# A change to a kernel

A Trainium2 kernel in Tile. Each change is traced through the code before it is run; then its result is given, and at the end why.

## The inputs

From the reference program:

~~~python
D_MODEL = 1024
BATCH = 1
SEQ = 256
DEPTH = 2
GRID_W = 64
CTX_LEN = 256
N_Q_HEADS = 8
N_KV_HEADS = 2
HEAD_DIM = 128
ATTN_WIDTH = N_Q_HEADS * HEAD_DIM
KV_WIDTH = N_KV_HEADS * HEAD_DIM
ROPE_AXIS_DIM = HEAD_DIM // 2
ROPE_THETA = 10000.0
Q_BLOCK = 128
SGU_GROUPS = 8
SGU_WIDTH = 512
SGU_CHUNK = 128
FOURIER_GROUPS = 4
FOURIER_WIDTH = 512
N_BRANCHES = 3
FFN_HIDDEN = -(-8 * D_MODEL // (3 * 256)) * 256
Q_END = ATTN_WIDTH
K_END = Q_END + KV_WIDTH
V_END = K_END + KV_WIDTH
SGU_END = V_END + 2 * SGU_WIDTH
FOURIER_END = SGU_END + FOURIER_WIDTH
IN_WIDTH = FOURIER_END + N_BRANCHES * D_MODEL
DEEPNORM_ALPHA = (2 * DEPTH) ** 0.25
DEEPNORM_BETA = (8 * DEPTH) ** -0.25
LN_EPS = 1e-6
RMS_EPS = 1e-6
kernel_name = 'hybrid_gated_attn_gmlp_fourier_dit_block'
_drawn_inputs = setup_inputs
def setup_inputs(seed: int = 0) -> dict:
    key = jax.random.key(seed)
    ks = jax.random.split(key, 24)
    f32 = jnp.float32
    L, D = DEPTH, D_MODEL
    def nrm(k, shape, scale):
        return jax.random.normal(k, shape, f32) * scale
    return {
        'x': nrm(ks[0], (BATCH, SEQ, D), 1.0),
        'c': nrm(ks[1], (BATCH, D), 1.0),
        'ctx': nrm(ks[2], (BATCH, CTX_LEN, D), 1.0),
        'c_ctx': nrm(ks[3], (D,), 1.0),
        'w_ada': nrm(ks[4], (L, D, 6 * D), D ** -0.5),
        'b_ada': nrm(ks[5], (L, 6 * D), 0.01),
        'w_in': nrm(ks[6], (L, D, IN_WIDTH), D ** -0.5),
        'q_gain': 1.0 + nrm(ks[7], (L, HEAD_DIM), 0.02),
        'k_gain': 1.0 + nrm(ks[8], (L, HEAD_DIM), 0.02),
        'sgu_ln_g': 1.0 + nrm(ks[9], (L, SGU_WIDTH), 0.02),
        'sgu_ln_b': nrm(ks[10], (L, SGU_WIDTH), 0.02),
        'w_spatial': nrm(ks[11], (L, SGU_GROUPS, SGU_CHUNK, SGU_CHUNK), SGU_CHUNK ** -0.5),
        'b_spatial': 1.0 + nrm(ks[12], (L, SGU_GROUPS, SGU_CHUNK), 0.02),
        'w_br_attn': nrm(ks[13], (L, ATTN_WIDTH, D), ATTN_WIDTH ** -0.5),
        'w_br_sgu': nrm(ks[14], (L, SGU_WIDTH, D), SGU_WIDTH ** -0.5),
        'w_br_fourier': nrm(ks[15], (L, FOURIER_WIDTH, D), FOURIER_WIDTH ** -0.5),
        'w_out': nrm(ks[16], (L, D, D), D ** -0.5 * DEEPNORM_BETA),
        'ln1_g': 1.0 + nrm(ks[17], (L, D), 0.02),
        'ln1_b': nrm(ks[18], (L, D), 0.02),
        'w_up': nrm(ks[19], (L, D, 2 * FFN_HIDDEN), D ** -0.5),
        'w_down': nrm(ks[20], (L, FFN_HIDDEN, D), FFN_HIDDEN ** -0.5 * DEEPNORM_BETA),
        'ln2_g': 1.0 + nrm(ks[21], (L, D), 0.02),
        'ln2_b': nrm(ks[22], (L, D), 0.02),
    }
def setup_inputs(seed=0):
    import zlib
    import numpy as np
    out = dict(_drawn_inputs(seed))
    spreads = {}
    factors = {'ctx': 5.416,
     'b_ada': 5.879,
     'q_gain': 22.561,
     'k_gain': 23.517,
     'sgu_ln_g': 23.731,
     'sgu_ln_b': 25.307,
     'b_spatial': 25.374}
    for name, (base, spread) in spreads.items():
        noise = np.random.default_rng([zlib.crc32(name.encode()), seed]).standard_normal(out[name].shape)
        drawn = base * np.exp(spread * noise) if base else spread * noise
        out[name] = __import__('jax').numpy.asarray(drawn.astype(out[name].dtype))
    for name, factor in factors.items():
        out[name] = (out[name] * factor).astype(out[name].dtype)
    return out
~~~

## The kernel

This version passes the check below. Parts that the changes do not touch are left out, as marked.

~~~python
import heapq
from contextlib import ExitStack
import numpy as np
import concourse.bass as bass
import concourse.tile as tile
from concourse import mybir
from concourse.masks import make_identity
F32 = mybir.dt.float32
F32R = mybir.dt.float32r
BF16 = mybir.dt.bfloat16
AF = mybir.ActivationFunctionType
ALU = mybir.AluOpType
AX = mybir.AxisListType
PSUM = bass.MemoryType.PSUM
DRAM = bass.MemoryType.DRAM
D = 1024
KD = 8
DEPTH = 2
SEQ = 256
HD = 128
NQ = 8
NKV = 2
SGW = 512
FH = 2816
KF = FH // 128
ALPHA = float((2 * DEPTH) ** 0.25)
EPS = 1e-6
SCALE = float(HD ** -0.5)
GELU_C = float(np.sqrt(2.0 / np.pi))
GELU_A = 0.044715
AHEAD = 2
BLOCKS = ["kq a q1 v u f", "q0 q1 v k a u f"]
RATE = [0.38, 0.5]
CLASSES = {"A": 34, "raw": 8, "whi": 3, "wlo": 3, "s": 6, "st": 64, "bank": 8, "const": 0, "dram": 0}
class View:
    def __init__(self, tile, idx, steps):
        self.tile, self.idx, self.steps = tile, idx, steps
    @property
    def shape(self):
        return [128] + list(self.idx.shape[1:])
    def _then(self, idx, *step):
        return View(self.tile, idx, self.steps + (step,))
    def __getitem__(self, key):
        return self._then(self.idx[key], "__getitem__", key)
    def bitcast(self, dt):
        return self._then(self.idx, "bitcast", dt)
    def unsqueeze(self, axis):
        return self._then(np.expand_dims(self.idx, axis), "unsqueeze", axis)
    def to_broadcast(self, shape):
        return self._then(np.broadcast_to(self.idx, [1] + list(shape[1:])), "to_broadcast", shape)
    def split(self, d):
        return self._then(self.idx.reshape(1, -1, d), "rearrange", "p (h d) -> p h d", d)
    def flat(self):
        return self._then(self.idx.reshape(1, -1), "rearrange", "p h d -> p (h d)", None)
    def columns(self):
        return self._then(self.idx.reshape(1, -1, 128)[:, :, 0], "rearrange", "o (j p) -> p (o j)", None, 128)
    def real(self):
        a = self.tile.ap
        for what, arg, *more in self.steps:
            if what == "rearrange":
                sizes = dict(zip("dp", more))
                a = a.rearrange(arg, **{k: n for k, n in sizes.items() if n})
            else:
                a = getattr(a, what)(arg)
        return a
    def span(self):
        return int(self.idx.min()), int(self.idx.max())
class TileRef(View):
    def __init__(self, cls, shape, dt, name):
        super().__init__(self, np.arange(int(np.prod(shape[1:]))).reshape([1] + list(shape[1:])), ())
        self.cls, self.full, self.dt, self.name = cls, list(shape), dt, name
        self.ap = None
        self.before, self.reads, self.writes = [], [], []
        self.first = self.last = None
class Engine:
    def __init__(self, plan, name):
        self._plan, self._name = plan, name
    def __getattr__(self, method):
        return lambda *a, **k: self._plan.add(self._name, method, a, k)
class Plan:
    ENGINES = ("tensor", "vector", "scalar", "gpsimd", "sync")
    LATENCY = {"tensor": 0.2, "vector": 0.15, "scalar": 0.14, "gpsimd": 0.1, "sync": 2.2}
    def __init__(self, classes):
        self.classes = classes
        self.ops = []
        for e in self.ENGINES:
            setattr(self, e, Engine(self, e))
    def tile(self, cls, shape, dt, name):
        return TileRef(cls, shape, dt, name)
    def add(self, eng, method, args, kw):
        outs = [kw["out"] if "out" in kw else args[0]]
        if kw.get("accum_out") is not None:
            outs.append(kw["accum_out"])
        every = [a for a in (*args, *kw.values()) if isinstance(a, View)]
        ins = [a for a in every if not any(a is o for o in outs)]
        outs = [o for o in outs if isinstance(o, View)]
        self.ops.append((eng, method, args, kw, outs, ins, self.cost(eng, method, args, kw, outs, ins)))
    def cost(self, eng, method, args, kw, outs, ins):
        src = ins[0] if ins else outs[0]
        n = max(v.idx.size for v in (outs[0:1] or ins[0:1]))
        if eng == "tensor":
            if method == "transpose":
                return 0.109
            if kw["rhs"].tile.dt == F32R:
                return max(n, 256) * 0.4434e-3 + 0.0045
            return max(4 * n / 2400, 0.214)
        if eng == "scalar":
            c = src.idx.size / 1200 + (0.05 if src.tile.cls == "bank" else 0.093)
            c += 0.18 if isinstance(kw.get("scale"), View) else 0
            return c + (0.093 if kw.get("accum_out") is not None else 0)
        if eng == "vector":
            n = max(v.idx.size for v in (*outs[:1], *ins))
            wide = [v for v in ins if v.idx.size > 8]
            fast = (method in ("tensor_scalar", "tensor_copy") and len(wide) == 1
                    and wide[0].tile.cls != "bank")
            return n / (1920 if fast else 960) + 0.07
        if eng == "gpsimd":
            return n / 440 + 0.1 if n > 64 else 0.4 + 0.19 * max(0, n - 1)
        return max(0.35, 128 * n * 4 / 400e3)
    @staticmethod
    def shares(eng, ins):
        return eng == "gpsimd" or eng == "vector" and sum(v.tile.cls not in ("bank", "dram") for v in ins) >= 2
    def place(self):
        for i, (_, _, _, _, outs, ins, _) in enumerate(self.ops):
            for v in (*outs, *ins):
                t = v.tile
# ... lines 127 to 129 left out
        free = {c: list(range(n)) for c, n in self.classes.items() if n}
        held = {}
        self.deps = []
        for i, (_, _, _, _, outs, ins, _) in enumerate(self.ops):
            deps = set()
            tiles = {id(v.tile): v.tile for v in (*outs, *ins)}.values()
            for t in tiles:
                if t.first == i and t.cls in free:
                    if not free[t.cls]:
                        raise RuntimeError(f"no {t.cls} slot for {t.name}: {sorted(o.name for k, o in held.items() if k[0] == t.cls)}")
                    t.slot = free[t.cls].pop(0)
                    old = held.get((t.cls, t.slot, "old"))
                    if old is not None:
                        t.before = [j for j, _, _ in old.reads + old.writes]
                    held[t.cls, t.slot] = t
            for v in ins:
                a, b = v.span()
# ... lines 147 to 158 left out
            for v in ins:
                if v.tile.cls != "const" or v.tile.name != "idn":
                    v.tile.reads.append((i, *v.span()))
            deps.discard(i)
            self.deps.append(deps)
            for t in tiles:
                if t.last == i and t.cls in free:
                    free[t.cls].append(t.slot)
                    held[t.cls, t.slot, "old"] = held.pop((t.cls, t.slot))
    def order(self):
        n = len(self.ops)
        users = [[] for _ in range(n)]
        waits = [len(d) for d in self.deps]
        for i, d in enumerate(self.deps):
            for j in d:
# ... lines 174 to 225 left out
    def emit(self, nc, pools):
        self.place()
        for i in self.order():
            eng, method, args, kw, outs, ins, _ = self.ops[i]
            for v in (*outs, *ins):
                t = v.tile
                if t.ap is None:
                    tag = f"{t.cls}{t.slot}" if t.cls in self.classes and self.classes[t.cls] else t.name
                    t.ap = pools[t.cls].tile(t.full, t.dt, name=t.name, tag=tag)
            real = lambda a: a.real() if isinstance(a, View) else a
            getattr(getattr(nc, eng), method)(*map(real, args), **{k: real(a) for k, a in kw.items()})
class HL:
    def __init__(self, hi, lo):
        self.hi, self.lo = hi, lo
    def cols(self, a, b):
        return HL(self.hi[:, a:b], self.lo[:, a:b])
class Builder:
    def __init__(self, plan, io):
        self.nc, self.io = plan, io
        self.half = None
        self.ada_queue = []
        self.gate_rows = {}
        self.bg = []
        self.rate = 0.0
        self.credit = 0.0
    def a_tile(self, shape, dt, name):
        return self.nc.tile("A", shape, dt, name)
    def s_tile(self, shape, name, dt=F32):
        return self.nc.tile("s", shape, dt, name)
    def st(self, shape, name):
        return self.nc.tile("st", shape, F32, name)
    def bank(self, tag, shape, name):
        return self.nc.tile("bank", shape, F32, name)
    def const(self, shape, name):
        return self.nc.tile("const", shape, F32, name)
# ... lines 261 to 274 left out
    def tick(self):
        self.credit += self.rate
        while self.credit >= 1.0:
            self.credit -= 1.0
            self.bg_step()
    def bg_step(self):
        while self.bg:
            try:
                next(self.bg[0])
                return True
            except StopIteration:
                self.bg.pop(0)
        return False
    def bg_drain(self):
        while self.bg_step():
            pass
        self.credit = 0.0
    def load_w(self, src, shape, resident=False):
        nc = self.nc
        raw = self.nc.tile("raw", shape, F32, "raw")
        nc.sync.dma_start(raw, src)
        if resident:
            hi = self.a_tile(shape, F32R, "rhi")
            lo = self.a_tile(shape, F32R, "rlo")
        else:
            hi = self.nc.tile("whi", shape, F32R, "whi")
            lo = self.nc.tile("wlo", shape, F32R, "wlo")
        nc.scalar.activation(hi, raw, AF.Copy)
        nc.vector.tensor_tensor(lo, raw, hi.bitcast(F32), op=ALU.subtract)
        return hi, lo
    def row_bc(self, src, n, name):
        t = self.a_tile([128, n], F32, name)
        self.nc.sync.dma_start(t, src.to_broadcast([128, n]))
        return t
    def const_hl(self, src, shape, name):
        raw = self.nc.tile("raw", [128] + shape, F32, "rawc")
        self.nc.sync.dma_start(raw, src)
        t = self.a_tile([128, 2] + shape, F32R, name)
        d = HL(t[:, 0], t[:, 1])
        self.split_sbuf(d, raw)
        return d, t
    def mm3(self, out, pairs, tick=False):
        n = len(pairs)
        for i, (l, r) in enumerate(pairs):
            self.mm3_step(out, l, r, i == 0, i == n - 1)
            if tick:
                self.tick()
    def mm3_step(self, out, l, r, first, last):
        mm = self.nc.tensor.matmul
        mm(out, lhsT=l.hi, rhs=r.hi, start=first, stop=False)
        mm(out, lhsT=l.hi, rhs=r.lo, start=False, stop=False)
        mm(out, lhsT=l.lo, rhs=r.hi, start=False, stop=last)
    def split_psum(self, dst, src):
        self.nc.scalar.activation(dst.hi, src, AF.Copy)
        self.nc.vector.tensor_tensor(dst.lo, src, dst.hi.bitcast(F32), op=ALU.subtract)
    split_sbuf = split_psum
    def rpow(self, src, n, name):
        r = self.st([128, n], name)
        self.nc.gpsimd.tensor_tensor(r, src, self.mhalf[:, 0:n], op=ALU.pow)
        return r
    def ln_stats(self, x, width, eps):
        nc = self.nc
        nchunk = width // 512
        st = self.st([128, nchunk, 6], f"bst{nchunk}")
        for i in range(nchunk):
            nc.vector.bn_stats(st[:, i], x[:, i * 512:(i + 1) * 512])
        mv = self.st([128, 2], "mv")
        nc.vector.bn_aggr(mv, st)
        ve = self.st([128, 1], "ve")
        nc.vector.tensor_scalar(ve, mv[:, 1:2], eps, None, op0=ALU.add)
        rs = self.rpow(ve, 1, "rstd")
        return mv[:, 0:1], rs
    def sum_stats(self, x, sm, tag):
        nc = self.nc
        nm = self.st([128, 1], "nm" + tag)
        nc.vector.tensor_scalar(nm, sm, -1.0 / D, None, op0=ALU.mult)
        ss = self.st([128, 1], "ss" + tag)
        nc.scalar.activation(self.junk["a"], x, AF.Square, bias=nm, accum_out=ss)
        nc.vector.tensor_scalar(ss, ss, 1.0 / D, EPS, op0=ALU.mult, op1=ALU.add)
        return nm, self.rpow(ss, 1, "rs" + tag)
    def setup(self):
        nc, io = self.nc, self.io
        self.idn = nc.tile("const", [128, 128], F32, "idn")
        self.junk = {e: nc.tile("const", [128, D], BF16, "junk" + e) for e in "va"}
        self.mhalf = self.const([128, 8], "mhalf")
        nc.gpsimd.memset(self.mhalf, -0.5)
        self.ccol = self.const([128, KD, 2], "ccol")
        nc.sync.dma_start(self.ccol, io["c_col"])
        self.crow = [nc.tile("A", [1, D], F32, f"crow{s}") for s in range(2)]
        for s in range(2):
            nc.sync.dma_start(self.crow[s], io["c_row"][s:s + 1, :])
        self.ones = nc.tile("const", [1, 128], F32, "ones")
        nc.gpsimd.memset(self.ones, 1.0)
        self.bada = self.const([128, DEPTH, 48], "bada")
        nc.sync.dma_start(self.bada, io["b_ada"])
    def silu_setup(self):
        nc, io = self.nc, self.io
        self.silc = self.const([128, KD, 2], "silc")
        th = self.st([128, KD, 2], "th16")
        nc.scalar.activation(th, self.ccol, AF.Tanh, scale=0.5)
        nc.vector.scalar_tensor_tensor(self.silc, th, 1.0, self.ccol, op0=ALU.add, op1=ALU.mult)
        nc.vector.tensor_scalar(self.silc, self.silc, 0.5, None, op0=ALU.mult)
        self.silb = []
        self.mod = {}
        for l in range(DEPTH):
            for s in range(2):
                self.mod[l, s] = self.const([128, 48], f"mod{l}{s}")
    def silu_rows(self, s):
        nc = self.nc
        cb = self.const([128, D], f"silb{s}")
        for h in range(2):
            p = self.bank("at", [128, 512], "cbp")
            nc.tensor.matmul(p, lhsT=self.ones, rhs=self.crow[s][:, h * 512:(h + 1) * 512], start=True, stop=True)
            t2 = self.s_tile([128, 512], "thb")
            nc.scalar.activation(t2, p, AF.Tanh, scale=0.5)
            nc.vector.scalar_tensor_tensor(cb[:, h * 512:(h + 1) * 512], t2, 1.0, p, op0=ALU.add, op1=ALU.mult)
        self.silb.append(cb)
    def ada_tile(self, l, j, streams, raw=None):
        nc = self.nc
        if raw is None:
            raw = self.nc.tile("raw", [128, D], F32, "raw")
            nc.sync.dma_start(raw, self.io["w_ada_t"][l, j])
        for s in streams:
            nc.vector.scalar_tensor_tensor(self.junk["v"], raw, 0.5, self.silb[s], op0=ALU.mult, op1=ALU.mult,
                                           accum_out=self.mod[l, s][:, j:j + 1])
    def ada_fin(self, l, g, s):
        nc = self.nc
        m = self.mod[l, s][:, g * 8:(g + 1) * 8]
        b = self.bada[:, l, g * 8:(g + 1) * 8]
        if g in (1, 4):
            nc.vector.scalar_tensor_tensor(m, m, 1.0, b, op0=ALU.add, op1=ALU.add)
        elif g in (2, 5):
            nc.vector.tensor_tensor(m, m, b, op=ALU.add)
            nc.vector.tensor_scalar(m, m, 0.5, None, op0=ALU.mult)
            d = nc.tile("dram", [1, D], F32, f"gate{l}{g}{s}")
            nc.sync.dma_start(d.columns(), m)
            self.gate_rows[l, g, s] = d
        else:
            nc.vector.tensor_tensor(m, m, b, op=ALU.add)
    def ada_enqueue(self, l, g, streams):
        for j in range(8):
            self.ada_queue.append(lambda j=j: self.ada_tile(l, g * 8 + j, streams))
        def fin():
            for s in streams:
                self.ada_fin(l, g, s)
        self.ada_queue.append(fin)
    def ada_step(self, n=1):
        for _ in range(n):
            if self.ada_queue:
                self.ada_queue.pop(0)()
    def normalise(self, x, xn, sm=None):
        nc = self.nc
        nb = self.st([128, 1], "nb_n")
        if sm is None:
            mu, rs = self.ln_stats(x, D, EPS)
            nc.vector.scalar_tensor_tensor(nb, mu, -1.0, rs, op0=ALU.mult, op1=ALU.mult)
        else:
            nm, rs = self.sum_stats(x, sm, "n")
            nc.vector.tensor_tensor(nb, nm, rs, op=ALU.mult)
        nc.scalar.activation(xn, x, AF.Identity, scale=rs, bias=nb)
    def mod_feature(self, xns, f, l, g, s, dst, p=None):
        nc = self.nc
        n = 128 * len(xns)
        p = p or self.bank("tr", [128, n], "trp")
        for i, xn in enumerate(xns):
            nc.tensor.transpose(p[:, i * 128:(i + 1) * 128], xn[:, f * 128:(f + 1) * 128], self.idn)
        m = self.mod[l, s]
        sh, sc = m[:, g * 8 + f:g * 8 + f + 1], m[:, (g + 1) * 8 + f:(g + 1) * 8 + f + 1]
        a = self.s_tile([128, n], "moda")
        nc.scalar.activation(a, p, AF.Identity, scale=sc, bias=sh)
        nc.vector.tensor_copy(dst.hi, a)
        nc.vector.tensor_tensor(dst.lo, a, dst.hi.bitcast(F32), op=ALU.subtract)
    def z_block(self, l, b, toks, evac, resident=None):
        self.z_blocks(l, [(b, toks, evac)], W=resident)
    def load_z(self, l, b, c, resident=False):
        return self.load_w(self.io["w_in_tok"][l, b, c], [128, 2, 512], resident=resident)
    def z_blocks(self, l, parts, pre=None, W=None, keep=None, early=None):
        banks = [[self.bank("mm", [128, 512], "zp") for _ in toks] for _, toks, _ in parts]
        held = []
        if pre:
            pre(0)
        for c in range(4):
            w = []
            for b, _, _ in parts:
                if W:
                    p = W[c]
                elif early and (b, c) in early:
                    p = early[b, c]
                else:
                    p = self.load_z(l, b, c, b == keep)
                w.append(p)
                if b == keep:
                    held.append(p)
            every = [(p, i) for p, (_, toks, _) in enumerate(parts) for i in range(len(toks))]
            order = [(kk, p, i) for kk in range(2) for p, i in every]
            if c == 3:
                order = [(kk, p, i) for p, i in every for kk in range(2)]
            done = -1
            for kk, p, i in order:
                k = 2 * c + kk
                if pre and kk > done:
                    done = kk
                    if k + 1 < KD:
                        pre(k + 1)
                _, toks, evac = parts[p]
                hi, lo = w[p]
                self.mm3_step(banks[p][i], toks[i](k), HL(hi[:, kk], lo[:, kk]), k == 0, k == KD - 1)
                if k == KD - 1:
                    evac(i, banks[p][i])
                self.tick()
        return held
    def rope_tables(self, l):
        nc, io = self.nc, self.io
        g = self.const([128, 2, 128], f"qkg{l}")
        for i in range(2):
            nc.sync.dma_start(g[:, i], io["qk_gain"][l, i:i + 1, :].to_broadcast([128, HD]))
        cs = self.s_tile([128, 2, 2, 128], "ropecs")
        nc.sync.dma_start(cs, io["rope"])
        T = self.a_tile([128, 2, 2, 2, 128], F32, "ropeT")
        for i in range(2):
            for a in range(2):
                nc.vector.tensor_tensor(T[:, i, a], cs[:, a], g[:, i:i + 1, :].to_broadcast([128, 2, 128]), op=ALU.mult)
        return g, T
    def qk_gain_rope(self, src, nh, dst, which, stream, idx):
        nc = self.nc
        g, T = self.rope
# ... lines 501 to 512 left out
    def rms(self, src, nh, name):
        nc = self.nc
        ss = self.st([128, nh], "rmsss")
        for h in range(nh):
            nc.scalar.activation(self.junk["a"][:, 0:128], src[:, h * 128:(h + 1) * 128], AF.Square, accum_out=ss[:, h:h + 1])
        nc.vector.tensor_scalar(ss, ss, 1.0 / HD, EPS, op0=ALU.mult, op1=ALU.add)
        return self.rpow(ss, nh, name)
    def gelu2(self, src, dst):
        nc = self.nc
        sq = self.s_tile([128, 512], "gsq")
        nc.scalar.activation(sq, src, AF.Square, scale=float(np.sqrt(GELU_A)))
        nc.vector.scalar_tensor_tensor(sq, sq, 1.0, src, op0=ALU.add, op1=ALU.mult)
        nc.scalar.activation(sq, sq, AF.Tanh, scale=GELU_C)
        nc.vector.scalar_tensor_tensor(dst, sq, 1.0, src, op0=ALU.add, op1=ALU.mult)
    def attention(self, A, head, stream):
        nc = self.nc
        kvh = head // (NQ // NKV)
        nk = 4 if stream == 0 else 2
        k0 = 4 - nk
        V, N = A["V"], A["N"]
# ... lines 533 to 586 left out
    def heads_to_feature(self, toks, n, dst, off=0):
        nc = self.nc
        N = len(toks) * 128
        for h in range(n):
            tp = self.bank("tr", [128, N], "thp")
            for i, q in enumerate(toks):
                nc.tensor.transpose(tp[:, i * 128:(i + 1) * 128], q[:, h * 128:(h + 1) * 128], self.idn)
            self.split_psum(dst[off + h], tp)
    def spatial(self, l, streams, v2, u2, gT, wsp, bsp, own):
        nc = self.nc
        for s in streams:
            for half in range(2):
                b = self.bank("at", [128, 4, 2, 64], "sgp")
                for gi in range(4):
                    g = half * 4 + gi
                    nc.tensor.matmul(b[:, gi], lhsT=wsp[:, g], rhs=v2[s][:, :, g * 64:(g + 1) * 64], start=True, stop=True)
                for gi in range(4):
                    g = half * 4 + gi
# ... lines 605 to 607 left out
            for f in range(4):
                tp = self.bank("tr", [128, 256], "sgt")
                for i in range(2):
                    nc.tensor.transpose(tp[:, i * 128:(i + 1) * 128], u2[s][:, i, f * 128:(f + 1) * 128], self.idn)
                d = gT[f].cols(s * 256, s * 256 + 256)
                nc.scalar.activation(d.hi, tp, AF.Copy, scale=0.5)
                nc.vector.scalar_tensor_tensor(d.lo, tp, 0.5, d.hi.bitcast(F32), op0=ALU.mult, op1=ALU.subtract)
                if f % 2:
                    yield
    def fourier(self, N, streams, ft, fT, fTt, dt, dc, own):
# ... lines 618 to 621 left out
        for s in streams:
            for gp in range(2):
                b = self.bank("at", [128, 2, 256], "fop")
                for gi in range(2):
                    g = gp * 2 + gi
                    self.mm3(b[:, gi], [(ft[2 * s + i].cols(g * 128, g * 128 + 128), HL(dt.hi[:, i], dt.lo[:, i])) for i in range(2)])
                A = self.a_tile([128, 2, 2, 256], F32R, "foa")
                self.split_psum(HL(A[:, 0], A[:, 1]), b)
                yield
                pcb = self.bank("at", [128, 2, 130], "fpc")
                self.mm3(pcb, [(HL(dc.hi[:, 0], dc.lo[:, 0]), HL(A[:, 0, :, 0:130], A[:, 1, :, 0:130]))])
                psb = self.bank("tr", [128, 2, 128], "fps")
                self.mm3(psb, [(HL(dc.hi[:, 1], dc.lo[:, 1]), HL(A[:, 0, :, 128:256], A[:, 1, :, 128:256]))])
                sn = self.s_tile([128, 2, 128], "fos")
                nc.scalar.activation(sn, psb, AF.Copy)
                y = self.s_tile([128, 2, 256], "foy")
                nc.vector.tensor_copy(y[:, :, 0:129:128], pcb[:, :, 0:129:128])
# ... lines 639 to 643 left out
    def gates(self, l, j, hT, N, out, own):
        for b in range(3):
            hi, lo = self.load_w(self.io["w_gate"][l, j, b], [128, KD, 128])
            p = self.bank("mm", [128, N], "gp")
            self.mm3(p, [(HL(hi[:, k], lo[:, k]), hT[k]) for k in range(KD)], tick=True)
            if self.half is None:
                t = self.a_tile([128, 2, 512], F32, "gth")
                own[id(t)] = [t, 2]
                th, self.half = t[:, 0, 0:N], t
            else:
                t, self.half = self.half, None
                th = t[:, 1, 0:N]
            self.nc.scalar.activation(th, p, AF.Tanh, scale=0.5)
            out.append((th, t))
    def merge(self, l, j, t, own, aT, gT, fT, N, dst):
        nc, io = self.nc, self.io
        srcs = [(0, 0, aT), (1, 0, gT), (1, 4, fT)]
        wb = [None, None]
        for b, (ci, k0, src) in enumerate(srcs):
            if wb[ci] is None:
                wb[ci] = self.load_w(io["w_br"][l, j, ci], [128, KD, 128])
            hi, lo = wb[ci]
            p = self.bank("mm", [128, N], "bp")
            self.mm3(p, [(HL(hi[:, k0 + k], lo[:, k0 + k]), src[k]) for k in range(len(src))])
            nc.vector.scalar_tensor_tensor(t[b][0], t[b][0], 1.0, p, op0=ALU.add, op1=ALU.mult)
        a, b, c = (x[0] for x in t)
        nc.gpsimd.tensor_tensor(a, a, b, op=ALU.add)
        nc.vector.tensor_tensor(c, c, a, op=ALU.add)
        for s, d in enumerate(dst):
            self.split_sbuf(d, c[:, s * 256:s * 256 + 256])
    def down_steps(self, banks, lhs, whi, wlo, first, last):
        mm = self.nc.tensor.matmul
        c = [slice(0, 512), slice(512, 1024)]
        for h in range(2):
            mm(banks[h], lhsT=lhs.hi, rhs=whi[:, c[h]], start=first, stop=False)
            mm(banks[h], lhsT=lhs.hi, rhs=wlo[:, c[h]], start=False, stop=False)
        for h in range(2):
            mm(banks[h], lhsT=lhs.lo, rhs=whi[:, c[h]], start=False, stop=last)
    def proj_pair(self, w, nk, src, done, tail=2, each=None):
        lhs = lambda k, i: src[k].cols(i * 128, i * 128 + 128)
        b = [[self.bank("mm", [128, 512], "pj") for _ in range(2)] for _ in range(2)]
        n1 = nk - tail
        W = {}
        for k in range(n1):
            hi, lo = self.load_w(w[k], [128, D])
            for i in range(2):
                self.down_steps(b[i], lhs(k, i), hi, lo, k == 0, False)
            if each:
                each(k)
        for k in range(n1, nk):
            W[k] = self.load_w(w[k], [128, D], resident=tail > 2)
        for i in range(2):
            for k in range(n1, nk):
                self.down_steps(b[i], lhs(k, i), W[k][0], W[k][1], k == 0, k == nk - 1)
            done(i, b[i])
    def proj_streams(self, w, nk, src, done, tail, each):
        lhs = lambda k, s, i: src[s][k].cols(i * 128, i * 128 + 128)
        b = {(s, i): [self.bank("mm", [128, 512], "pj") for _ in range(2)] for s in range(2) for i in range(2)}
        n1 = nk - tail
        for k in range(n1):
            hi, lo = self.load_w(w[k], [128, D])
            for s, i in b:
                self.down_steps(b[s, i], lhs(k, s, i), hi, lo, k == 0, False)
            each(k)
        W = {k: self.load_w(w[k], [128, D], resident=True) for k in range(n1, nk)}
        for s, i in b:
            for k in range(n1, nk):
                self.down_steps(b[s, i], lhs(k, s, i), W[k][0], W[k][1], k == 0, k == nk - 1)
            done(s, i, b[s, i])
    def proj_norm(self, w, nk, src, tail, gate, res, done, W=None):
        nc = self.nc
        mm = nc.tensor.matmul
        lhs = lambda k, i: src[k].cols(i * 128, i * 128 + 128)
        b = [[self.bank("mm", [128, 512], "pj") for _ in range(2)] for _ in range(2)]
        n1 = nk - tail
        for k in range(n1):
            hi, lo = self.load_w(w[k], [128, D])
            for i in range(2):
                self.down_steps(b[i], lhs(k, i), hi, lo, k == 0, False)
        W = W or {}
        for k in range(n1, nk):
            if k not in W:
                W[k] = self.load_w(w[k], [128, D], resident=True)
        for i in range(2):
            x = res[i]
            y = self.a_tile([128, D], F32, "y")
            st = self.st([128, 2, 6], "bst2")
            for h in range(2):
                c = slice(h * 512, (h + 1) * 512)
                for k in range(n1, nk):
                    hi, lo = W[k]
                    self.mm3_step(b[i][h], lhs(k, i), HL(hi[:, c], lo[:, c]), k == 0, k == nk - 1)
                nc.vector.tensor_tensor(y[:, c], b[i][h], gate[:, c], op=ALU.mult)
                nc.vector.scalar_tensor_tensor(y[:, c], x[:, c], ALPHA, y[:, c], op0=ALU.mult, op1=ALU.add)
                nc.vector.bn_stats(st[:, h], y[:, c])
            mv = self.st([128, 2], "mv")
            nc.vector.bn_aggr(mv, st)
            ve = self.st([128, 1], "ve")
            nc.vector.tensor_scalar(ve, mv[:, 1:2], EPS, None, op0=ALU.add)
            done(i, y, x, mv, self.rpow(ve, 1, "rstd"))
    def scale_norm(self, y, x, mv, rs, ln):
        nc = self.nc
        nc.vector.scalar_tensor_tensor(y, y, mv[:, 0:1], ln[0], op0=ALU.subtract, op1=ALU.mult)
        sx = self.st([128, 1], "smx")
        nc.vector.scalar_tensor_tensor(x, y, rs, ln[1], op0=ALU.mult, op1=ALU.add, accum_out=sx)
        return sx
    def gated(self, banks, gate):
        y = self.a_tile([128, D], F32, "y")
        for h in range(2):
            c = slice(h * 512, (h + 1) * 512)
            self.nc.vector.tensor_tensor(y[:, c], banks[h], gate[:, c], op=ALU.mult)
        return y
    def add_norm(self, y, x, ln):
        nc = self.nc
        sm = self.st([128, 1], "smp")
        nc.vector.scalar_tensor_tensor(y, x, ALPHA, y, op0=ALU.mult, op1=ALU.add, accum_out=sm)
        nm, rs = self.sum_stats(y, sm, "p")
        nc.vector.scalar_tensor_tensor(y, y, nm, ln[0], op0=ALU.add, op1=ALU.mult)
        sx = self.st([128, 1], "smx")
        nc.vector.scalar_tensor_tensor(x, y, rs, ln[1], op0=ALU.mult, op1=ALU.add, accum_out=sx)
        return sx
    def gate_row(self, l, g, s):
        t = self.a_tile([128, D], F32, f"grow{s}")
        self.nc.sync.dma_start(t, self.gate_rows[l, g, s].to_broadcast([128, D]))
        return t
    def ln_rows(self, l, i):
        return [self.row_bc(self.io["ln"][l, 2 * i + k:2 * i + k + 1, :], D, f"lnrow{k}") for k in range(2)]
    def swiglu2(self, gate, up):
        nc = self.nc
        th = self.s_tile(gate.shape, "hth")
        nc.scalar.activation(th, gate, AF.Tanh, scale=0.5)
        nc.vector.scalar_tensor_tensor(th, th, 1.0, gate, op0=ALU.add, op1=ALU.mult)
        nc.vector.tensor_tensor(th, th, up, op=ALU.mult)
        return th
    def up_tile(self, w, hT, a, b, dst):
        nc = self.nc
        ps = []
        for hi, lo in w:
            p = self.bank("mm", [128, b - a], "up")
            self.mm3(p, [(HL(hi[:, k], lo[:, k]), hT[k].cols(a, b)) for k in range(KD)])
            ps.append(p)
        th = self.swiglu2(*ps)
        for i, d in enumerate(dst):
            self.split_sbuf(d, th[:, i * 256:i * 256 + 256])
    def mixer(self, l, hx, hx_tiles, hc, early, pre=None, after={}, after_merge=None):
        nc, io = self.nc, self.io
        both = l == 0
        streams = [0, 1] if both else [0]
        T = 2 * len(streams)
        N = 128 * T
        if not pre:
            self.rope = self.rope_tables(l)
        def lhs(i):
            if i < T:
                return lambda k: hx[k].cols(i * 128, i * 128 + 128)
            return lambda k: hc()[k].cols((i - 2) * 128, (i - 2) * 128 + 128)
        A = {"N": N, "last": streams[-1], "aT": [], "at": []}
        def kv_start():
# ... lines 802 to 804 left out
            V = A["V"] = [HL(vt[i // 2][:, i % 2, 0], vt[i // 2][:, i % 2, 1]) for i in range(4)]
            ktok = A["ktok"] = self.a_tile([128, 4, 256], F32, "ktok")
            def evac(i, ps):
                rk = self.rms(ps[:, 0:256], 2, "rk")
                kn = self.s_tile([128, 2, 128], "kn")
                nc.vector.tensor_tensor(kn, ps[:, 0:256].split(128),
                                        rk.unsqueeze(2).to_broadcast([128, 2, 128]), op=ALU.mult)
                self.qk_gain_rope(kn.flat(), 2, ktok[:, i], 1, i // 2, i % 2)
                self.split_psum(V[i], ps[:, 256:512])
            return 0, [lhs(i) for i in range(4)], evac
        def kv_end():
            self.heads_to_feature([A["ktok"][:, i] for i in range(4)], 2, A["kT"])
        rqs = A["rqs"] = [self.const([128, NQ], f"rqs{l}{i}") for i in range(T)]
        A["qT"], A["qt"] = [], []
        def q_start(b):
            qt = [self.a_tile([128, 2, 512], F32, "qtok") for _ in range(T // 2)]
            qtok = [qt[i // 2][:, i % 2] for i in range(T)]
            def evac(i, ps):
                rq = self.rms(ps, 4, "rq")
                nc.vector.tensor_scalar(rqs[i][:, 4 * b:4 * b + 4], rq, SCALE, None, op0=ALU.mult)
                self.qk_gain_rope(ps, 4, qtok[i], 0, i // 2, i % 2)
            return evac, qtok
        def q_end(b, qtok):
            o, ts = self.feats(4, N, f"qT{b}")
            A["qT"] += o
            A["qt"] += ts
            self.heads_to_feature(qtok, 4, o)
        def q_block(b):
            evac, qtok = q_start(b)
            self.z_block(l, 1 + b, [lhs(i) for i in range(T)], evac)
            q_end(b, qtok)
        def kv_block():
            self.z_blocks(l, [kv_start()])
            kv_end()
        def attend(rate):
            self.bg.append(self.attention_all(A, streams))
            self.rate = rate
        def kvq_block():
            kv = kv_start()
            evac, qtok = q_start(0)
            W = self.z_blocks(l, [kv, (1, [lhs(0), lhs(1)], evac)], pre, keep=1, early=early)
            kv_end()
            self.z_block(l, 1, [lhs(2), lhs(3)], lambda i, ps: evac(i + 2, ps), resident=W)
            q_end(0, qtok)
# ... lines 849 to 855 left out
            def evac(i, ps):
                d = v2[i // 2][:, i % 2]
                self.gelu2(ps, d)
                mu, rs = self.ln_stats(d, 512, 4 * EPS)
                nc.vector.scalar_tensor_tensor(d, d, mu, lnrow[:, 0], op0=ALU.subtract, op1=ALU.mult)
                nc.vector.scalar_tensor_tensor(d, d, rs, lnrow[:, 1], op0=ALU.mult, op1=ALU.add)
            self.z_block(l, 3, [lhs(i) for i in range(T)], evac)
        def u_block():
            for s in streams:
                u2[s] = self.a_tile([128, 2, 512], F32, f"u2_{s}")
            self.z_block(l, 4, [lhs(i) for i in range(T)], lambda i, ps: self.gelu2(ps, u2[i // 2][:, i % 2]))
        ft, ftt = [], []
        def f_block():
            ftt.extend(self.a_tile([128, 2, 512], F32R, f"ft{i}") for i in range(T))
            ft.extend(HL(t[:, 0], t[:, 1]) for t in ftt)
            self.z_block(l, 5, [lhs(i) for i in range(T)], lambda i, ps: self.split_psum(ft[i], ps))
# ... lines 872 to 893 left out
        mT = [[] for _ in streams]
        mt = [[] for _ in streams]
        for j in range(8):
# ... lines 897 to 899 left out
            if j % 2 == 0:
                for s in streams:
                    o, ts = self.feats(2, 256, f"mT{s}{j}")
                    mT[s] += o
                    mt[s] += ts
            self.merge(l, j, [g.pop(0) for _ in range(3)], own, A["aT"], gT, fT, N, [mT[s][j] for s in streams])
            self.ada_step((4 if j < 3 else 3) if both else 3)
            if after_merge:
                after_merge(j)
        return mT, mt
    def modulated(self, ys, l, g, s, dst, c0):
        for f in range(KD):
            self.mod_feature(ys, f, l, g, s, dst[f].cols(c0, c0 + 256))
    def run(self):
        nc, io = self.nc, self.io
        self.setup()
        src = {0: io["x"], 1: io["ctx"]}
        xs = {}
        def load_x(s):
            for i in range(2):
                t = self.a_tile([128, D], F32, f"x0{s}{i}")
                nc.sync.dma_start(t, src[s][i])
                xs[s, i] = t
        first = {}
        def load_first(f):
            if f < KD:
                w = self.a_tile([128, KD, 128], F32, "wsh")
                nc.sync.dma_start(w, io["w_ada_s"][f])
                r = self.a_tile([128, D], F32, "wsc")
                nc.sync.dma_start(r, io["w_ada_t"][0, 8 + f])
                first[f] = (w, r)
        xn = {}
        def norm_x(s):
            for i in range(2):
                xn[s, i] = self.a_tile([128, D], F32, f"xn{s}{i}")
                self.normalise(xs[s, i], xn[s, i])
        hT, ht = self.feats(8, 512, "hT")
        adp = self.bank("at", [128, 2, 128], "adp")
        def vectors(f, s):
            w, r = first[f]
            m = self.mod[0, s][:, f:f + 1]
            b = self.bada[:, 0, f:f + 1]
            p = adp[:, 0, 2 * f:2 * f + 2]
            if s == 0:
                for k in range(KD):
                    nc.tensor.matmul(p, lhsT=w[:, k], rhs=self.silc[:, k], start=k == 0, stop=k == KD - 1)
            nc.vector.tensor_tensor(m, p[:, s:s + 1], b, op=ALU.add)
            self.ada_tile(0, 8 + f, [s], r)
            m = self.mod[0, s][:, 8 + f:9 + f]
            nc.vector.scalar_tensor_tensor(m, m, 1.0, self.bada[:, 0, 8 + f:9 + f], op0=ALU.add, op1=ALU.add)
        trp = {}
        def feature(f, s):
            if s == 0:
                trp[f] = self.bank("tr", [128, 2, 256], "trp")
            self.mod_feature([xn[s, 0], xn[s, 1]], f, 0, 0, s, hT[f].cols(s * 256, s * 256 + 256), trp[f][:, s])
        def pre(f):
            load_first(f + AHEAD)
            if f == 5:
                self.rope = self.rope_tables(0)
            for s in range(2):
                if f or s:
                    vectors(f, s)
            for s in range(2):
                if f or s:
                    feature(f, s)
        load_x(0)
        load_first(0)
        self.silu_setup()
        norm_x(0)
        self.silu_rows(0)
        vectors(0, 0)
        feature(0, 0)
        early = {(0, 0): self.load_z(0, 0, 0)}
        load_x(1)
        early[1, 0] = self.load_z(0, 1, 0, True)
        self.silu_rows(1)
        for f in range(1, AHEAD):
            load_first(f)
        norm_x(1)
        for g in (2, 3, 4, 5):
            self.ada_enqueue(0, g, [0, 1])
        for g in (0, 1):
            self.ada_enqueue(1, g, [0, 1])
        for g in (2, 3, 4, 5):
            self.ada_enqueue(1, g, [0])
        mT, mt = self.mixer(0, hT, ht, None, early, pre)
        ln = self.ln_rows(0, 0)
        res = [[None, None], [None, None]]
        grow = {}
        for s in range(2):
            grow[s] = self.gate_row(0, 2, s)
            for i in range(2):
                res[s][i] = self.a_tile([128, D], F32, f"res{s}{i}")
                nc.sync.dma_start(res[s][i], src[s][i])
        h2, h2t = self.feats(8, 512, "h2")
        NH = 3
        wres = []
        def during_ctx(k):
            if k < NH:
                wres.append([self.load_w(io["w_up"][0, k, i], [128, KD, 128], resident=True)
                             for i in range(2)])
            if k == 5:
                self.modulated(ys[0], 0, 3, 0, h2, 0)
        ys = [[None, None], [None, None]]
        for s in range(2):
            y = ys[s]
            self.proj_pair(io["w_out"][0], KD, mT[s], lambda i, b: y.__setitem__(i, self.gated(b, grow[s])),
                           each=during_ctx if s else None)
            for i in range(2):
                sx = self.add_norm(y[i], res[s][i], ln)
                self.normalise(res[s][i], y[i], sx)
        hid = [[], []]
        hidt = [[], []]
        def hid_alloc(j):
            if j % 2 == 0:
                for s in range(2):
                    o, ts = self.feats(2, 256, f"hid{s}{j}")
                    hid[s].extend(o)
                    hidt[s].extend(ts)
        for j in range(NH):
            hid_alloc(j)
            self.up_tile(wres[j], h2, 0, 256, [hid[0][j]])
        self.modulated(ys[1], 0, 3, 1, h2, 256)
        for j in range(NH):
            self.up_tile(wres[j], h2, 256, 512, [hid[1][j]])
        for j in range(NH, KF):
            hid_alloc(j)
            w = [self.load_w(io["w_up"][0, j, i], [128, KD, 128]) for i in range(2)]
            self.up_tile(w, h2, 0, 512, [hid[0][j], hid[1][j]])
            self.ada_step(3)
        ln = self.ln_rows(0, 1)
        hn, hnt = [None, None], [None, None]
        y = [[None, None], [None, None]]
        grow = [self.gate_row(0, 5, s) for s in range(2)]
        def down_done(s, i, b):
            y[s][i] = self.gated(b, grow[s])
            if s == 0:
                sx = self.add_norm(y[s][i], res[s][i], ln)
                self.normalise(res[s][i], y[s][i], sx)
            if (s, i) == (1, 0):
                hn[0], hnt[0] = self.feats(8, 256, "hx")
                self.modulated(y[0], 1, 0, 0, hn[0], 0)
        self.proj_streams(io["w_down"][0], KF, hid, down_done, 6, lambda k: self.ada_step(1))
        def ctx_in():
            hn[1], hnt[1] = self.feats(8, 256, "hc")
            self.modulated(y[1], 1, 0, 1, hn[1], 0)
        W = {}
        def after_merge(j):
            if j >= 3 and len(W) < 5:
                W[len(W)] = self.load_w(io["w_out"][1, len(W)], [128, D], resident=True)
        for i in range(2):
            sxc = self.add_norm(y[1][i], res[1][i], ln)
            self.normalise(res[1][i], y[1][i], sxc)
        mT, mt = self.mixer(1, hn[0], hnt[0], lambda: hn[1], None, None, {"q1": ctx_in}, after_merge)
        ln = self.ln_rows(1, 0)
        grow = self.gate_row(1, 2, 0)
        h2, h2t = self.feats(8, 256, "h2")
        def done(i, y, x, mv, rs):
            sx = self.scale_norm(y, x, mv, rs, ln)
            nm, rs = self.sum_stats(x, sx, "n")
            nb = self.st([128, 1], "nb_n")
            nc.vector.tensor_tensor(nb, nm, rs, op=ALU.mult)
            for h in range(2):
                c = slice(h * 512, (h + 1) * 512)
                nc.vector.tensor_scalar(y[:, c], x[:, c], rs, nb, op0=ALU.mult, op1=ALU.add)
            ys.append(y)
        def mod(i):
            for f in range(KD):
                self.mod_feature([ys[i]], f, 1, 3, 0, h2[f].cols(i * 128, i * 128 + 128))
        ys = []
        self.proj_norm(io["w_out"][1], KD, mT[0], KD, grow, res[0], done, W)
        mod(0)
        hid, hidt = self.feats(KF, 256, "hid")
        W = []
        for i in range(2):
            b = [self.bank("mm", [128, 512], "ut") for _ in range(2)]
            for c in range(4):
                if i == 0:
                    W.append([self.load_w(io["w_up_tok"][p, c], [128, 2, 512], resident=True)
                              for p in range(2)])
                for kk in range(2):
# ... lines 1081 to 1086 left out
            th = self.swiglu2(*b)
            tp = self.bank("tr", [128, 4, 128], "hdt")
            for j in range(4):
                nc.tensor.transpose(tp[:, j], th[:, j * 128:(j + 1) * 128], self.idn)
# ... lines 1091 to 1098 left out
        grow = self.gate_row(1, 5, 0)
        def finish(i, y, x, mv, rs):
            for h in range(2):
                c = slice(h * 512, (h + 1) * 512)
                nc.vector.scalar_tensor_tensor(y[:, c], y[:, c], mv[:, 0:1], ln[0][:, c], op0=ALU.subtract, op1=ALU.mult)
                nc.vector.scalar_tensor_tensor(x[:, c], y[:, c], rs, ln[1][:, c], op0=ALU.mult, op1=ALU.add)
                nc.sync.dma_start(io["out"][i][:, c], x[:, c])
        self.proj_norm(io["w_down"][1], KF, hid, 7, grow, res[0], finish)
def lay_out(inputs):
    g = {k: np.asarray(v) for k, v in inputs.items()}
    L = DEPTH
# ... lines 1110 to 1146 left out
    cs = np.stack([np.tile(np.cos(ang), (1, 2)), np.tile(np.sin(ang), (1, 2))])
# ... lines 1148 to 1157 left out
def build(arrays):
    import concourse.bacc as bacc
    nc = bacc.Bacc("TRN2", target_bir_lowering=False, num_devices=1, dynamic_dma_scratch_size=1024)
    io = {k: nc.dram_tensor(f"in_{k}", v.shape, F32, kind="ExternalInput").ap() for k, v in arrays.items()}
    io["out"] = nc.dram_tensor("out_0", (2, 128, D), F32, kind="ExternalOutput").ap()
# ... lines 1163 to 1165 left out
    with tile.TileContext(nc) as tc, ExitStack() as ctx, tc.manual_schedule():
        sb = ctx.enter_context(tc.tile_pool(name="sb", bufs=1))
        ps = ctx.enter_context(tc.tile_pool(name="ps", bufs=1, space=PSUM))
        dr = ctx.enter_context(tc.tile_pool(name="dr", bufs=1, space=DRAM))
        b.idn.ap = sb.tile([128, 128], F32, name="idn", tag="idn")
# ... lines 1171 to 1173 left out
def kernel(**inputs):
    from concourse.bass_utils import run_bass_kernel_spmd
    arrays = lay_out(inputs)
    nc = build(arrays)
    r = run_bass_kernel_spmd(nc, [{f"in_{k}": v for k, v in arrays.items()}], core_ids=[0])
    return r.results[0]["out_0"].reshape(1, SEQ, D)
~~~

## The check

Each version is built for the chip and then run in the instruction-level simulator with its race detector on. The run must end, and the outputs must be finite and agree with the reference within bounds. A version can fail by a data race, a semaphore race, a deadlock, NaN or inf, wrong values, a read of memory that it has not written, or a refusal by the build. The simulator fills memory that was never written with NaN and refuses most reads of bytes that still belong to an earlier tile. Tile gives a tile its slot at its first write; tiles of one tag take their slots in the order in which the code first writes them, while other ready work may be reordered; a deadlock over slots is found when the kernel is built. The race detector takes semaphore waits and drains, with what follows from them, as order. Queue order serves between TensorE's matmuls and transposes, except in the row-tile case below; on another engine it does not order a compute instruction's write after an earlier compute instruction's read, whatever the distance. It also counts as data races, when nothing orders them, two engines on one PSUM bank and 32-partition quadrant, reads included; two matmuls from different row tiles of one tiling mode into one bank and quadrant; and two Pool instructions in which different Q7 cores both read or both write the same 16 partitions, the cores being counted from each operand's start partition. A wait on an engine's compute instruction covers its earlier compute instructions. Most reads of SBUF or PSUM bytes last written under another tensor's name are refused, padding included.

## Change 1, to the kernel above

~~~diff
--- before.py
+++ after.py
@@ -31,7 +31,8 @@
 AHEAD = 2
 BLOCKS = ["kq a q1 v u f", "q0 q1 v k a u f"]
 RATE = [0.38, 0.5]
-CLASSES = {"A": 34, "raw": 8, "whi": 3, "wlo": 3, "s": 6, "st": 64, "bank": 8, "const": 0, "dram": 0}
+KEEP = 5
+CLASSES = {"A": 34, "raw": 7, "whi": 3, "wlo": 3, "s": 6, "st": 64, "bank": 8, "const": 0, "dram": 0}
 class View:
     def __init__(self, tile, idx, steps):
         self.tile, self.idx, self.steps = tile, idx, steps
@@ -52,8 +53,8 @@
         return self._then(self.idx.reshape(1, -1, d), "rearrange", "p (h d) -> p h d", d)
     def flat(self):
         return self._then(self.idx.reshape(1, -1), "rearrange", "p h d -> p (h d)", None)
-    def columns(self):
-        return self._then(self.idx.reshape(1, -1, 128)[:, :, 0], "rearrange", "o (j p) -> p (o j)", None, 128)
+    def rows(self):
+        return self._then(self.idx, "rearrange", "o (j p) -> (o j) p", None, 128)
     def real(self):
         a = self.tile.ap
         for what, arg, *more in self.steps:
@@ -79,7 +80,7 @@
         return lambda *a, **k: self._plan.add(self._name, method, a, k)
 class Plan:
     ENGINES = ("tensor", "vector", "scalar", "gpsimd", "sync")
-    LATENCY = {"tensor": 0.2, "vector": 0.15, "scalar": 0.14, "gpsimd": 0.1, "sync": 2.2}
+    LATENCY = {"tensor": 0.2, "vector": 0.15, "scalar": 0.14, "gpsimd": 0.1, "sync": 2.6}
     def __init__(self, classes):
         self.classes = classes
         self.ops = []
@@ -406,8 +407,12 @@
         elif g in (2, 5):
             nc.vector.tensor_tensor(m, m, b, op=ALU.add)
             nc.vector.tensor_scalar(m, m, 0.5, None, op0=ALU.mult)
+            p = self.bank("tr", [8, 128], "gtp")
+            nc.tensor.transpose(p, m, self.idn)
+            r = nc.tile("s", [8, 128], F32, "grw")
+            nc.scalar.activation(r, p, AF.Copy)
             d = nc.tile("dram", [1, D], F32, f"gate{l}{g}{s}")
-            nc.sync.dma_start(d.columns(), m)
+            nc.sync.dma_start(d.rows(), r)
             self.gate_rows[l, g, s] = d
         else:
             nc.vector.tensor_tensor(m, m, b, op=ALU.add)
@@ -679,23 +684,23 @@
             mm(banks[h], lhsT=lhs.hi, rhs=wlo[:, c[h]], start=False, stop=False)
         for h in range(2):
             mm(banks[h], lhsT=lhs.lo, rhs=whi[:, c[h]], start=False, stop=last)
-    def proj_pair(self, w, nk, src, done, tail=2, each=None):
+    def proj_pair(self, w, order, src, done, keep=(), held=None, each=None):
+        held = held or {}
         lhs = lambda k, i: src[k].cols(i * 128, i * 128 + 128)
         b = [[self.bank("mm", [128, 512], "pj") for _ in range(2)] for _ in range(2)]
-        n1 = nk - tail
         W = {}
-        for k in range(n1):
-            hi, lo = self.load_w(w[k], [128, D])
-            for i in range(2):
-                self.down_steps(b[i], lhs(k, i), hi, lo, k == 0, False)
+        for n, k in enumerate(order):
+            W[k] = held[k] if k in held else self.load_w(w[k], [128, D], resident=k in keep)
+            if n < len(order) - 2:
+                for i in range(2):
+                    self.down_steps(b[i], lhs(k, i), W[k][0], W[k][1], n == 0, False)
             if each:
-                each(k)
-        for k in range(n1, nk):
-            W[k] = self.load_w(w[k], [128, D], resident=tail > 2)
+                each(n)
         for i in range(2):
-            for k in range(n1, nk):
-                self.down_steps(b[i], lhs(k, i), W[k][0], W[k][1], k == 0, k == nk - 1)
+            for k in order[-2:]:
+                self.down_steps(b[i], lhs(k, i), W[k][0], W[k][1], False, k == order[-1])
             done(i, b[i])
+        return {k: W[k] for k in keep}
     def proj_streams(self, w, nk, src, done, tail, each):
         lhs = lambda k, s, i: src[s][k].cols(i * 128, i * 128 + 128)
         b = {(s, i): [self.bank("mm", [128, 512], "pj") for _ in range(2)] for s in range(2) for i in range(2)}
@@ -976,11 +981,11 @@
         for f in range(1, AHEAD):
             load_first(f)
         norm_x(1)
-        for g in (2, 3, 4, 5):
+        for g in (2, 5, 3, 4):
             self.ada_enqueue(0, g, [0, 1])
         for g in (0, 1):
             self.ada_enqueue(1, g, [0, 1])
-        for g in (2, 3, 4, 5):
+        for g in (2, 5, 3, 4):
             self.ada_enqueue(1, g, [0])
         mT, mt = self.mixer(0, hT, ht, None, early, pre)
         ln = self.ln_rows(0, 0)
@@ -1003,8 +1008,12 @@
         ys = [[None, None], [None, None]]
         for s in range(2):
             y = ys[s]
-            self.proj_pair(io["w_out"][0], KD, mT[s], lambda i, b: y.__setitem__(i, self.gated(b, grow[s])),
-                           each=during_ctx if s else None)
+            done = lambda i, b: y.__setitem__(i, self.gated(b, grow[s]))
+            if s == 0:
+                held = self.proj_pair(io["w_out"][0], range(KD), mT[0], done, range(KD - KEEP, KD))
+            else:
+                order = [(k - KEEP) % KD for k in range(KD)]
+                self.proj_pair(io["w_out"][0], order, mT[1], done, (), held, during_ctx)
             for i in range(2):
                 sx = self.add_norm(y[i], res[s][i], ln)
                 self.normalise(res[s][i], y[i], sx)
~~~

### Trace

1. The diff in order.
   - `CLASSES["raw"]` goes from 8 to 7, and `KEEP = 5` is new.
   - `columns()` becomes `rows()`, a DRAM view "(o j) p" of a `[1, 1024]` tile.
   - `LATENCY["sync"]` goes from 2.2 to 2.6, which affects the modelled order only.
   - `ada_fin` for g in (2, 5) adds a bank tile `gtp` [8,128], a PE transpose, an `s` tile `grw` [8,128] and a ScalarE copy. The gate DMA now reads `grw`.
   - `proj_pair` takes an order, kept weights and held weights.
   - The ada queue order changes from (2, 3, 4, 5) to (2, 5, 3, 4) in both layers.
   - The layer 0 output projection keeps five weights from stream 0 and gives them to stream 1.

2. `raw` with 7 slots. `load_w` makes one raw tile, and its last readers are the activation and the subtract in the same call. `ada_tile` reads its raw within the call too. In program order each printed user needs one slot at a time, so `place` does not run out. Reuse carries `t.before`, the old reads and writes.

3. `rows()`. `_then(self.idx, "rearrange", ..., None, 128)` gives `more = (None, 128)`. Then `zip("dp", more)` gives p = 128 and the d entry is filtered out. The view is [8,128]. Its idx stays 0..1023, so the DRAM write span covers what `gate_row` reads. Element (j, p) lands at 128j + p, and the transpose gives r[j, p] = m[p, j], the same layout as the old column view. This closes.

4. Is the transpose legal? `m` is 128 partitions by 8 fp32 columns, `idn` is 128 by 128, and the output is 8 partitions by 128 fp32, 512 bytes of one bank. The Trainium skill's PSUM page allows TensorE to write PSUM and ScalarE to read it. `nc.scalar.activation(r, p, AF.Copy)` reads just the 8 by 128 outputs that the transpose wrote. The DMA reads `r` in SBUF, not PSUM. The planner records outs and ins for each added op, so m to p to r to d is a dependency chain.

5. Can the new bank be unavailable? `proj_streams` opens 2 × 2 × 2 = 8 banks and calls `each(k)`, that is `ada_step(1)`, with all 8 held. A `fin` for group 2 or 5 there would raise "no bank slot". Each group takes 9 queue entries, 8 tiles and a fin. There are 4 + 2 + 4 = 10 groups, so 90 entries. The new fins sit at:
   - layer 0: g2 at 9, g5 at 18, g3 at 27, g4 at 36;
   - layer 1: g0 at 45, g1 at 54, g2 at 63, g5 at 72, g3 at 81, g4 at 90.

   The printed consumption in mixer 0 is `(4 if j < 3 else 3)`, so 3·4 + 5·3 = 27. The up loop runs j = 3..21, 19 trips of 3, so 57. That makes 84 before `proj_streams`, whose steps take entries 85 to 90. The fin there is layer 1 g4, which needs no bank. Under the old order it would have been g5. The layer 1 reorder therefore closes this on the printed counts.

6. The same count for layer 0: is every group finished before its reader? After mixer 0, 27 entries are gone. In the old order those were exactly g2, g3 and g4. In the new order they are exactly g2, g5 and g3. Group 4 is entries 28 to 36.

7. Who reads group 4? `during_ctx` at k == 5 calls `self.modulated(ys[0], 0, 3, 0, h2, 0)`. In `mod_feature` with g = 3, `sh` is column 24 + f and `sc = m[:, (g + 1) * 8 + f:...]` is column 32 + f. Columns 32..39 of `mod[0, 0]` belong to group 4. For f = 0 the read is column 32, for f = 4 column 36, for f = 7 column 39. `nc.scalar.activation(a, p, AF.Identity, scale=sc, bias=sh)` takes it as the scale.

8. Is there an `ada_step` between mixer 0 and that read? The printed code there is `ln_rows`, `gate_row`, the `res` loads, `feats`, the two `proj_pair` calls and, between them, `add_norm` and `normalise`. None steps the queue. The next printed step is `self.ada_step(3)` in `for j in range(NH, KF)`, after `modulated` for both streams. Its first three trips take entries 28 to 36 and only then write columns 32..39. Earlier writers of `mod[0, s]` are `vectors`, which write columns f and 8 + f, so 0..15, and the queued groups. Nothing else printed fills 32..39.

9. Could a left-out line supply nine more steps? Parts of `mixer` (872 to 893, 897 to 899) and of `attention_all` are not shown, so this cannot be settled there. The printed evidence is that 27 equals exactly the three groups the old order needed, and that the layer 1 reorder only matters if 84 is the count before `proj_streams`. Both fit no hidden step.

10. Would the planner stop it? `place` makes dependencies on recorded writes. The group 4 accumulations come later in program order, so the read cannot depend on them; they can only wait on the read. The const tile already has its address from other columns, so its bytes there are unwritten.

11. The remaining place, `proj_pair`. Stream 0 runs 0..7 and keeps 3..7, ten `A` tiles. Its peak is about mT 8, ln 2, gates 2, res 4, kept 10, y 2 = 28, taking one `A` tile per pair of `feats` features (its body is not shown). Stream 1 runs 3, 4, 5, 6, 7, 0, 1, 2. The held pairs 3..7 end at n = 0..4. At n = 5 the count is mT 4, ln 2, gate 1, res 4, ys 2, `wres` 12, `h2` 8 = 33 of 34. `start` is `n == 0` and `stop` falls on `order[-1]`, k = 2. The tail weights 1 and 2 and the passing 0 fit in three `whi` slots. This holds.

12. Weighing. The riskiest new resource, the gate bank inside `proj_streams`, is kept clear by the layer 1 order. The same reorder in layer 0 pushes the group 4 scale past its reader. On the printed counts this holds on every schedule: columns 32..39 of `mod[0, s]` are read as a scale before anything writes them. The bytes would hold the NaN fill, and NaN would follow into `h2`, but the read comes first. The forecast is a failure by reading memory never written, with hidden steps in the mixer as the only visible way out.

Verdict before the run: it reads memory that it has not written, or goes out of bounds (chance of passing: 12 in 100).

### Result

The version read memory that it had not written, or went out of bounds.

~~~text
RuntimeError: Attempt to read data for sbuf tensor mod00_143 (id: 37) accessed memory that's uninitialized
~~~

## Trying a fix

Steps 6 to 8 found this fault. `mod00_143` in the message is likely `mod[0, 0]`, whose columns 32..39 are the unwritten scale. The layer 0 queue line alone is at fault: group 4 must be finished within the 27 mixer entries, so (2, 3, 4, 5) is needed there.

~~~diff
--- before.py
+++ after.py
@@ -982,5 +982,5 @@
             load_first(f)
         norm_x(1)
-        for g in (2, 5, 3, 4):
+        for g in (2, 3, 4, 5):
             self.ada_enqueue(0, g, [0, 1])
         for g in (0, 1):
~~~

Entries 1 to 27 are again groups 2, 3 and 4, so columns 24..39 are finished before `modulated` reads them. Group 5 ends at entry 36, in the up loop at j = 5, after `up_tile` has released its banks and `s` tile, and before `gate_row(0, 5, s)`. Layer 1 keeps its order, so no gate bank falls in `proj_streams`. The remaining risk is a fault that the early stop hid, or a modelled order that now changes. Chance of passing: 88 in 100.

The patched version passed the check.

The run confirms that the restored layer 0 order passes, with the layer 1 order, row-shaped gate write and kept weights intact; the patched version was not run on a chip. It cures the fault, giving up only early completion of layer 0 group 5. "so (2, 3, 4, 5) is needed there" is too strong: (2, 4, 3, 5) also finishes groups 2 to 4 by entry 27, and nine more steps before the read would be another mend.

## Why change 1 failed

A column used as a scale must be written before its reader in the code's program order; the checker refuses the read when, as here, the bytes were never written. Before the change, the layer 0 order protected these lines by placing group 4's fin at entry 27, the mixer's last.

A chip would be harmed: in the code the writes follow the read, so the scale would be whatever those bytes held. Not run.

The trace in hindsight. Step 7 decided it, with the counts of steps 5, 6 and 8. The results settle step 9's doubt: the left-out mixer lines did not fill the columns in time, and the patched version passed with the layer 0 order alone restored. Step 9 overstates one support: `proj_streams` makes 16 steps, so the layer 1 reorder matters for any count from 74 to 89 before it, not only 84; nine hidden steps, a count of 93, still fall outside that range.

Step 11 overcounts; under its own one tile per pair, `mT` tiles die as their weights pass:
- "y 2 = 28": only the pair (6, 7) of stream 0 is left when `y` begins. The sum is 5 + 2 + 2 + 4 + 10 + 1 = 24, and with the second `y` and that pair gone, still 24.
- "mT 4" and "= 33": at n = 5 pairs (4, 5) and (6, 7) are finished, and the `ys[0]` tiles are last read before the eighth `h2` tile is first written, so at most 2 + 2 + 1 + 4 + 2 + 12 + 7 = 30.

Both still fit 34. Step 11's tile size rests on `feats`, whose body is left out. No second fault showed.

To carry over. When a change reorders deferred work drained by a fixed number of steps, count the entries drained before each consumer and check that every column it reads belongs to a finished group, including a neighbouring group reached through `(g + 1) * 8`.
